# A change to a kernel

A Trainium2 kernel in raw Bass. Each change is traced through the code before it is run; then its result is given, and at the end why.

## The inputs

From the reference program:

~~~python
D_MODEL = 2048
BATCH = 1
SEQ = 256
DEPTH = 1
DEC_BATCH = 8
DEC_SEQ = 1
PAST_LEN = 2048
PAGE_SIZE = 128
F32 = jnp.float32
HEAD_DIM = 128
RET_HEADS = D_MODEL // (2 * HEAD_DIM)
NSA_HEADS = D_MODEL // (2 * HEAD_DIM)
NSA_KV_HEADS = 2
RET_W = RET_HEADS * HEAD_DIM
NSA_W = NSA_HEADS * HEAD_DIM
KV_W = NSA_KV_HEADS * HEAD_DIM
MIX_W = RET_W + NSA_W
RET_CHUNK = 128
RET_ROPE_THETA = 10000.0
ROPE_THETA = 500000.0
ROT_DIM = HEAD_DIM // 4
CMP_BLOCK = 64
SEL_TOPK = 16
WINDOW = 512
WIN_Q_BLOCK = 128
SEL_Q_BLOCK = 64
N_GROUPS = 4
EXPERTS_PER_GROUP = 8
N_EXPERTS = N_GROUPS * EXPERTS_PER_GROUP
EXPERT_TOPK = 2
D_EXPERT = 512
MOE_BLOCK = 128
LN_EPS = 1e-5
GN_EPS = 1e-5
NEG = -1e30
DEEPNORM_ALPHA = (2 * DEPTH) ** 0.25
DEEPNORM_BETA = (8 * DEPTH) ** -0.25
SPLITS = (RET_W, RET_W, RET_W, RET_W, NSA_W, KV_W, KV_W, KV_W, KV_W, KV_W, KV_W, NSA_HEADS * 3)
IN_W = sum(SPLITS)
kernel_name = 'retnet_nsa_hymba_hmoe_deepnorm_step'
~~~

The reference program's inputs, by name, type and shape:

~~~text
x_prompt: float32 [1, 256, 2048]
x_sample: float32 [8, 1, 2048]
cache_cmp_k: float32 [1, 160, 128, 2, 128]
cache_cmp_v: float32 [1, 160, 128, 2, 128]
cache_sel_k: float32 [1, 160, 128, 2, 128]
cache_sel_v: float32 [1, 160, 128, 2, 128]
cache_win_k: float32 [1, 8, 512, 2, 128]
cache_win_v: float32 [1, 8, 512, 2, 128]
state_ret: float32 [1, 8, 8, 128, 128]
page_table: int32 [8, 16]
w_in: float32 [1, 2048, 6680]
w_cmp_k: float32 [1, 64, 128]
w_cmp_v: float32 [1, 64, 128]
ret_gn_g: float32 [1, 1024]
w_o: float32 [1, 2048, 2048]
ln1_g: float32 [1, 2048]
ln1_b: float32 [1, 2048]
w_group: float32 [1, 2048, 4]
b_group: float32 [1, 4]
w_expert: float32 [1, 2048, 32]
b_expert: float32 [1, 32]
w_gate: float32 [1, 32, 2048, 512]
w_up: float32 [1, 32, 2048, 512]
w_down: float32 [1, 32, 512, 2048]
ln2_g: float32 [1, 2048]
ln2_b: float32 [1, 2048]
~~~

## The kernel

This version passes the check below. Parts that the changes do not touch are left out, as marked.

~~~python
from contextlib import ExitStack
import numpy as np
import concourse.bass as bass
from concourse import mybir
F32 = mybir.dt.float32
I32 = mybir.dt.int32
ALU = mybir.AluOpType
F32R = mybir.dt.float32r
ACT = mybir.ActivationFunctionType
AX_X = mybir.AxisListType.X
P = 128
D = 2048
KT = D // P
NP_TOK, NS_TOK = 256, 8
# ... lines 15 to 24 left out
CHUNK = 512
# ... lines 26 to 31 left out
BS = 32
# ... lines 33 to 158 left out
SLOT = 4 * CHUNK
# ... lines 160 to 181 left out
    arena, ps, ft, cst = m.arena, m.ps, m.xt, m.cst
# ... lines 183 to 218 left out
    S = {n: sem(n) for n in names.split()}
# ... lines 220 to 792 left out
def phase_s(nc, block, a, o, m, sem):
    arena, ps, xt, ident, tr = m.arena, m.ps, m.xt, m.cst[:, 0:P], m.s_t
# ... lines 795 to 804 left out
    prob, probw, prob_c = w(2, CHUNK + 4), w(2, P + 4), w(256)
# ... lines 806 to 816 left out
    keys_t = w(2, 5, CHUNK)
# ... lines 818 to 829 left out
    S = {n: sem(n) for n in names.split()}
# ... lines 831 to 961 left out
    def _(v):
# ... lines 963 to 980 left out
        def peaks(h):
            v.wait_ge(S["s_scored"], 8 * h + 8)
            v.scalar_tensor_tensor(prob[:, h, 0:CHUNK].rearrange("p (j k) -> p j k", j=4), ps[:, h, :].rearrange("p (j k) -> p j k", j=4),
# ... lines 984 to 1027 left out
        v.memset(prob[:, :, CHUNK:CHUNK + 4], NEG)
# ... lines 1029 to 1036 left out
        for h in (0, 1):
            v.scalar_tensor_tensor(prob[0:32, h, CHUNK:CHUNK + 4], ps[0:32, 3, 256 + 8 * h:260 + 8 * h], SCALE, s_("mine", 32)[:, 0:4], ALU.mult, ALU.add)
# ... lines 1039 to 1095 left out
    def _(pe):
# ... lines 1097 to 1133 left out
        def turn_probs(h):
# ... lines 1135 to 1138 left out
            pe.transpose(ps[0:4, 3, 128:160], prob[0:32, h, CHUNK:CHUNK + 4], ident[0:32, 0:32])
# ... lines 1140 to 1210 left out
                for h in (0, 1):
                    last = pe.matmul(ps[:, 3, 336 + 33 * h:369 + 33 * h], s_("to_half", 16)[:, h * P:(h + 1) * P], selrow[0:16, :],
                                     start=True, stop=True)
                last.then_inc(S["s_selb"], 1)
            if i == 10:
                turn_peaks(0)
            if i == 11:
                turn_back(0)
            if i == 12:
                totals(0)
            if i == 14:
                turn_probs(0)
        retained(range(0, 6))
        turn_peaks(1)
        values(0)
        turn_back(1)
        values(1)
        totals(1)
        values(2)
        turn_probs(1)
        values(3)
        values(4)
        fold(0)
        values(5)
        retained(range(6, NS_TOK)).then_inc(S["s_or"], 1)
        fold(1)
        values(6)
        pe.wait_ge(S["s_gated"], 1)
        pe.transpose(ps[:, 2, 256:320], o_n[0:64, :], id64).then_inc(S["s_ft"], 1)
        values(7)
        fold(2)
        fold(3).then_inc(S["s_ot"], 1)
def project_in(sp, a, m, n):
    slot = PLACE[n]
    sp.dma_start(view(m.arena, slot * SLOT, KT, P), a["w_o"].rearrange("(k p) n -> p k n", p=P)[:, :, n * P:(n + 1) * P]
                 ).then_inc(m.full[slot], 16)
def phase_m(nc, a, o, m, sem):
    arena, ps, xt = m.arena, m.ps, m.xt
    _, _, (cr, CR) = constants()
    r_ = lambda n, r=P: m.cr[0:r, CR[n][0]:CR[n][0] + CR[n][1]]
    ident = r_("ident")
    ring = view(arena, 0, NSLOT, SLOT)
    h = view(arena, H0, 3, D)
    ht = view(arena, LN0, KT, T)
    sums_y = view(arena, LN0, 2, D)
    w_r = view(arena, WR0, KT, NG + NE)
    n_lg = NG + NE
    lasting = Taker(arena, XT0 - 68, XT0)
    agg, rstd, shift, gb_x = lasting(3, 2), lasting(3), lasting(3), lasting(2, KT)
    code, ov_code, gate_w = lasting(2, 3), lasting(2, 3), lasting(2, 3)
    code_g = lasting(2, 3)
    late = Taker(arena, WR0, XT0 - 452)
    acc_s, ln_rows, same = late(CHUNK), late(2, CHUNK), late(P)
    fin, s_stat, s_mv, s_dev, s_nmean, s_rstd, same_32 = late(2, 4, 6), late(6), late(2), late(1), late(1), late(1), late(BS)
    sm, top = Taker(arena, TMP0, XT0 - 452), Taker(arena, XT0 - 452, XT0 - 68)
    stats = sm(3, KT, 6)
    gb_r, cols = sm(2, KT), sm(2, n_lg)
    spread, lg_t = top(2, n_lg), top(T)
    gb_in = sm(P)
    bias, lg = sm(n_lg), sm(3, n_lg)
    w_beta = view(arena, sm.at, KT, n_lg)
    gm, gs, tm, goh, pg = sm(3), sm(3), sm(3), sm(3, NG), sm(3, NG)
    el, sel = sm(3, NG, EPG), sm(3, EPG)
    em, es, m1, m2 = sm(3), sm(3), sm(3), sm(3)
    oh = [sm(3, EPG), sm(3, EPG)]
    e12 = [sm(3, NG, EPG), sm(3, NG, EPG)]
    both, sums = sm(3, NE), sm(2, NE)
    keys, above, wide, place = sm(NE), sm(NE), sm(NE), sm(NE)
    nb, scan = sm(NE), sm(2, NE)
    rank, ovb, more = sm(2, 3), sm(2, 3), sm(2, 3)
    over_f, order_f = sm(NOVER + 1), sm(NE - N_FIRST)
    hold = Taker(arena, XT0 - 452, XT0 - 68)
    hb, hs = hold(2 * P), hold(2, 2, BS)
    big = Taker(arena, XT0, END)
    xg, xs = big(4, P), big(KT, BS)
    pick, pick_w, pick_1 = big(3, P), big(3, P), big(3, P)
    ye = big(D)
    versus, stepped = view(ye, 0, NE, NE), view(ye, 0, len(STEPS), NE)
    ge, listed = view(ye, 0, NOVER, NE), view(ye, NOVER * NE, NE - N_FIRST, NE)
    at_block, in_block, prod = view(ye, 1536, 3, NE), view(ye, 1632, 3, NE), view(ye, 1728, 2, 3, NE)
# ... lines 1291 to 1297 stand in the diff
    full = m.full
    wg = a["w_gate"].rearrange("e (p k) f -> e p k f", p=P)
    wu = a["w_up"].rearrange("e (p k) f -> e p k f", p=P)
    wd = a["w_down"].rearrange("e (u p j) f -> e u p j f", p=P, j=2)
    n_wo = 16
    final_first = n_wo + 12 * (NE - 1)
    def chunk_slot(e, j):
        return PLACE[(n_wo + 12 * e + j) % NSLOT]
    n_pairs = 6 * NE
    def in_two(u):
        return chunk_slot(u // 6, u % 6 * 2) == NSLOT - 1
    def pair_landed(e, i):
        u = 6 * e + i
        return m.pair_full[u % N_PAIRS], 16 * sum(2 if in_two(v) else 1 for v in range(u % N_PAIRS, u + 1, N_PAIRS))
    def down_landed(e, f):
        if e == NE - 1 and f >= 2:
            return [(m.final_full[f - 2], 16)]
        return [] if f % 2 else [pair_landed(e, 4 + f // 2)]
    def over_pair(j):
        return (("gate", "up")[j // 2 % 2], j // 4 * 2 + j % 2) if j < 8 else ("down", j - 8)
    n_static = n_wo + 12 * NE
    last_use = {PLACE[c % NSLOT]: c for c in range(n_static)}
    by_use = sorted(range(NSLOT), key=lambda s: last_use[s])
    own, spare = by_use[0:5], by_use[5:]
    assert all(last_use[s] < final_first for s in own)
    ln2, squares, centred = [ring[:, s] for s in own[0:2]], ring[:, own[3]], ring[:, own[4]]
    ends = Taker(arena, own[2] * SLOT, (own[2] + 1) * SLOT)
    yq, sel_q = [ends(CHUNK), ends(CHUNK)], [ends(T_WIDE), ends(T_WIDE)]
    shares, total, less, spread_of = ends(2, 8), ends(2, 4), ends(2), ends(2)
    def over_slot(c):
        s = spare[c % len(spare)]
        fills = (s in PLACE[0:n_wo]) + 1 + c // len(spare)
        free = (S["used"], last_use[s] + 1) if c < len(spare) else (S["o_used"], c - len(spare) + 1)
        return s, 16 * fills, free
    position = POSITION
    ends_position = [b + 1 == NB or position[b + 1] != position[b] for b in range(NB)]
    held = [b for b in range(NB) if not ends_position[b]]
    n_units = 9
    final = NB - 1
    assert NB % 4 == 2 and ends_position[final] and ends_position[final - 1]
    def hidden_done(b):
        if b in held:
            return S["d_gu"], held.index(b) + 1
        return S["used"], n_wo + 12 * position[b] + 8
    def down_done(b):
        if b in held:
            return S["d_dn"], held.index(b) + 1
        return S["used"], n_wo + 12 * position[b] + 12
    h_by_k = [h[0:n, t].rearrange("p (k q) -> p k q", k=KT) for t, (_, n) in enumerate(TOK)]
    in_order = lambda t, n: h[0:n, t].rearrange("p (k q) -> p q k", k=KT)
    with nc.Block() as block:
        def extra(eng):
            eng.wait_ge(S["c_idx"], 1)
            return eng.value_load(m.over[0:1, NOVER:NOVER + 1], min_val=0, max_val=NOVER)
        @block.sync
        def _(sp):
            def one_weight(s, eid, j, landed):
                what, i = over_pair(j)
                if what == "down":
                    sp.dma_start(ring[:, s], wd[eid, i // 2, :, i % 2, :]).then_inc(landed, 16)
                else:
                    src = (wg if what == "gate" else wu)[eid, :, 4 * i:4 * i + 4, :]
                    sp.dma_start(ring[:, s].rearrange("p (k f) -> p k f", k=4), src).then_inc(landed, 16)
            def weight_pair(s, eid, i, landed):
                both = view(arena, s * SLOT, 2 * SLOT)
                if i >= 4:
                    sp.dma_start(both.rearrange("p (j f) -> p j f", j=2), wd[eid, i - 4]).then_inc(landed, 16)
                else:
                    src = (wg, wu)[i % 2][eid, :, i // 2 * 8:i // 2 * 8 + 8, :]
                    sp.dma_start(both.rearrange("p (k f) -> p k f", k=8), src).then_inc(landed, 16)
            for c in range(N_EARLY, n_wo):
                project_in(sp, a, m, c)
            for e in range(NE):
                eid = e
                if e == N_FIRST:
                    sp.wait_ge(S["c_order"], 1)
                if e >= N_FIRST:
                    eid = sp.value_load(m.order[0:1, e - N_FIRST:e - N_FIRST + 1], min_val=0, max_val=NE - 1)
                for i in range(6):
                    c, landed = n_wo + 12 * e + 2 * i, pair_landed(e, i)[0]
                    if 6 * e + i == n_pairs - 1:
                        for j in (0, 1):
                            sp.wait_ge(S["used"], c + j - NSLOT + 1)
                            one_weight(chunk_slot(e, 2 * i + j), eid, 2 * i + j, m.final_full[j])
                    elif in_two(6 * e + i):
                        for j in (0, 1):
                            sp.wait_ge(S["used"], c + j - NSLOT + 1)
                            one_weight(chunk_slot(e, 2 * i + j), eid, 2 * i + j, landed)
                    else:
                        sp.wait_ge(S["used"], c + 1 - NSLOT + 1)
                        weight_pair(chunk_slot(e, 2 * i), eid, i, landed)
            for k, name in enumerate(("ln2_g", "ln2_b")):
                sp.wait_ge(S["used"], last_use[own[k]] + 1)
                sp.dma_start(ln2[k], a[name].broadcast_to([P, D])).then_inc(S["f_ln"], 16)
            n_over = extra(sp)
            def over(i):
                with sp.If(n_over > i):
                    eid = sp.value_load(m.over[0:1, i:i + 1], min_val=0, max_val=NE - 1)
                    for j in range(12):
                        s, _, free = over_slot(12 * i + j)
                        sp.wait_ge(*free)
                        one_weight(s, eid, j, full[s])
                    if i + 1 < NOVER:
                        over(i + 1)
            over(0)
            for half in (0, 1):
                sp.wait_ge(S["f_o"], half + 1)
                cols = slice(half * D // 2, (half + 1) * D // 2)
                sp.dma_start(o["y_p"][0, 0:P, cols], sums_y[:, 0, cols]).then_inc(S["f_st"], 16)
            sp.wait_ge(S["f_so"], 1)
            for c in range(4):
                sp.dma_start(o["y_s"].rearrange("a b d -> (a b) d")[:, c * CHUNK:(c + 1) * CHUNK], acc_s[BS * c:BS * c + NS_TOK, :]
                             ).then_inc(S["f_st"], 16)
            sp.wait_ge(S["f_st"], 16 * 8)
# ... lines 1412 to 1424 stand in the diff
            A = nc.scalar
            for part in range(4):
                act.dma_start(ht[:, 4 * part:4 * part + 4, :],
                              a["x_t"].rearrange("p (k t) -> p k t", k=KT)[:, 4 * part:4 * part + 4, :]).then_inc(S[f"c_x{part}"], 16)
                if part == 0:
                    act.dma_start(m.cr, a["const_r"]).then_inc(S["c_in"], 16)
                    act.dma_start(w_r, a["w_r"].rearrange("p (k n) -> p k n", k=KT)).then_inc(S["c_in"], 16)
                    for j, name in enumerate(("ln1_g", "ln1_b")):
                        act.dma_start(gb_in[KT * j:KT * j + KT, :], a[name].rearrange("a (k p) -> (a k) p", p=P)).then_inc(S["c_in"], 16)
                        act.dma_start(gb_x[:, j, :], a[name].rearrange("a (p k) -> p (a k)", p=P)).then_inc(S["c_in"], 16)
                    act.dma_start(bias, a["b_r"].broadcast_to([P, n_lg])).then_inc(S["c_in"], 16)
            for n in range(KT):
                act.wait_ge(S["c_tr"], n + 1)
                if n == KT - 1:
                    act.wait_ge(S["c_lt"], 1)
                    A.copy(lg_t[0:n_lg, :], ps[0:n_lg, 4, 0:T]).then_inc(S["c_lt_in"], 1)
                    act.wait_ge(S["c_stats"], 1)
                eight = slice(n * P // KT, (n + 1) * P // KT)
                for t in (0, 1):
                    A.copy(in_order(t, P)[:, eight, :], ps[:, 2 + n % 2, t * P:(t + 1) * P].rearrange("p (q k) -> p q k", k=KT))
                A.copy(in_order(2, NS_TOK)[:, eight, :], ps[0:NS_TOK, 2 + n % 2, 2 * P:3 * P].rearrange("p (q k) -> p q k", k=KT)).then_inc(S["c_rows_in"], 1)
            act.wait_ge(S["c_mv"], 1)
            A.activation(rstd, agg[:, :, 1], ACT.Sqrt, bias=r_("eps")).then_inc(S["c_std"], 1)
            act.wait_ge(S["c_h"], 1)
            for t, (t0, n) in enumerate(TOK):
                A.activation(h[0:n, t], h[0:n, t], ACT.Identity, bias=shift[0:n, t:t + 1], scale=rstd[0:n, t:t + 1]).then_inc(S["c_h"], 1)
                if t == 0:
                    act.wait_ge(S["c_gx"], 1)
                    A.activation(pg, pg, ACT.Exp).then_inc(S["c_exp"], 1)
            act.wait_ge(S["c_sub"], 1)
            A.activation(m1, m1, ACT.Exp).then_inc(S["c_exp"], 1)
            def gathered(b):
                act.wait_ge(S["d_gath"], b + 1)
                A.copy(xg.rearrange("p k q -> p (k q)"), ps[:, 2, :]).then_inc(S["d_xg"], 1)
            def hidden(b):
                act.wait_ge(*hidden_done(b))
                A.activation(hb[64:P, :], ps[0:64, 0, 0:2 * P], ACT.Silu).then_inc(S["d_sil"], 1)
            def hidden_turned(b):
                act.wait_ge(S["d_ht"], b + 1)
                A.copy(hs.rearrange("p c u s -> p (c u s)"), ps[:, 1, 0:4 * BS]).then_inc(S["d_hs"], 1)
            def gates_turned(n, first, rows):
                act.wait_ge(S["d_turn"], n + 1)
                A.copy(sel_t[first:first + rows, 0:T], ps[0:rows, 5, 0:T]).then_inc(S["d_turned"], 1)
            def outputs(b, first):
                act.wait_ge(*down_done(b))
                for n in range(4):
                    last = A.copy(ye[first:first + BS, n * CHUNK:(n + 1) * CHUNK], ps[BS * n:BS * n + BS, 4, :])
                last.then_inc(S["d_ye"], 1)
            def over(i):
                with act.If(n_over > i):
                    act.wait_ge(S["o_gath"], i + 1)
                    A.copy(xg.rearrange("p k q -> p (k q)"), ps[:, 2, :]).then_inc(S["o_xg"], 1)
                    act.wait_ge(S["o_turn"], i + 1)
                    A.copy(sel_t[64:96, 0:T], ps[0:BS, 5, 0:T]).then_inc(S["o_turned"], 1)
                    act.wait_ge(S["o_used"], 12 * i + 8)
                    A.activation(hb[64:P, :], ps[0:64, 0, 0:2 * P], ACT.Silu).then_inc(S["o_sil"], 1)
                    act.wait_ge(S["o_ht"], i + 1)
                    A.copy(hs.rearrange("p c u s -> p (c u s)"), ps[:, 1, 0:4 * BS]).then_inc(S["o_hs"], 1)
                    act.wait_ge(S["o_used"], 12 * i + 12)
                    for n in range(4):
                        last = A.copy(ye[64:96, n * CHUNK:(n + 1) * CHUNK], ps[BS * n:BS * n + BS, 4, :])
                    last.then_inc(S["o_ye"], 1)
                    if i + 1 < NOVER:
                        over(i + 1)
            gathered(0)
            for b in range(NB):
                if b == HOIST:
                    n_over = extra(act)
                if b == final:
                    act.wait_ge(S["d_turn"], N_GROUP)
                    A.copy(sel_q[0][:, 0:T], ps[:, 5, 0:T])
                    A.copy(sel_q[1][:, 0:T], ps[:, 6, 0:T]).then_inc(S["d_turned"], 1)
                hidden(b)
                if b + 1 < NB:
                    gathered(b + 1)
                hidden_turned(b)
                if b % 4 == 1 and b < final:
                    gates_turned(b // 4, 0, P)
                if b == 0:
                    act.wait_ge(S["c_idx"], 1)
                if b < final - 1:
                    outputs(b, BS * (b % 4))
                elif b < final:
                    act.wait_ge(*down_done(b))
                    A.copy(yq[0], ps[:, 4, :]).then_inc(S["d_ye"], 1)
# ... lines 1510 to 1513 left out
            def totals(t):
                for c in range(4):
                    chunk = slice(c * CHUNK, (c + 1) * CHUNK)
# ... lines 1517 to 1541 left out
        def _(v):
# ... lines 1543 to 1562 left out
            for n in range(KT):
# ... lines 1564 to 1567 left out
                v.wait_ge(S["used"], n + 1)
# ... lines 1569 to 1647 left out
            v.tensor_tensor(pick_f, pick_wf, pick_1f, ALU.add).then_inc(S["d_sel"], 1)
# ... lines 1649 to 1657 left out
            def select(of, first, at, n, over=None):
# ... lines 1659 to 1678 left out
                last.then_inc(S["d_sel" if over is None else "o_sel"], 1)
# ... lines 1680 to 1685 left out
            def turned(b):
                v.wait_ge(S["d_xt"], b + 1)
                v.tensor_tensor(xs_4, turned_rows, per_row[0], ALU.mult).then_inc(S["d_xm"], 1)
                v.wait_ge(S["d_xm"], b + 1)
                v.tensor_tensor(xs_4, xs_4, per_row[1], ALU.add).then_inc(S["d_xs"], 1)
            def hidden(b):
                v.wait_ge(S["d_sil"], b + 1)
                v.tensor_tensor(hb[64:P, :], hb[64:P, :], ps[64:P, 0, 0:2 * P], ALU.mult).then_inc(S["d_hb"], 1)
            def add_unit(u):
                if u < 8:
                    out = sums_y[:, u // 4, u % 4 * CHUNK:(u % 4 + 1) * CHUNK]
# ... lines 1697 to 1699 left out
            def add_outputs(n):
                for u in range(n_units):
                    v.wait_ge(S["d_comb"], n_units * n + u + 1)
                    add_unit(u).then_inc(S["d_add"], 1)
            def own_added():
                for t in (0, 1):
                    v.wait_ge(S["d_pair"], t + 1)
                    for c in range(4):
                        out = sums_y[:, t, c * CHUNK:(c + 1) * CHUNK]
# ... lines 1709 to 1711 left out
            def residual(c):
                chunk = slice(c * CHUNK, (c + 1) * CHUNK)
                v.wait_ge(S["d_spread"], c + 1)
                for t, (_, n) in enumerate(TOK):
                    R = slice(0, n) if t < 2 else slice(BS * c, BS * c + n)
                    out = sums_y[R, t, chunk] if t < 2 else acc_s[R]
                    some = in_order(t, n)[:, c * CHUNK // KT:(c + 1) * CHUNK // KT, :]
# ... lines 1719 to 1721 left out
                last.then_inc(S["d_ln_free"], 1)
# ... lines 1723 to 1773 left out
            v.sem_inc(S["d_ln_free"], 1)
# ... lines 1775 to 1794 left out
            for b in range(NB):
# ... lines 1796 to 1799 left out
                if b == final:
                    v.wait_ge(S["d_ye"], final)
# ... lines 1802 to 1809 left out
                if b % 4 == 2 and b // 4 + 1 < N_GROUP:
                    v.wait_ge(S["d_turn"], b // 4 + 1)
# ... lines 1812 to 1829 left out
            for c in range(4):
                chunk = slice(c * CHUNK, (c + 1) * CHUNK)
# ... lines 1832 to 1842 left out
            done.link(v.scalar_tensor_tensor(acc_s, acc_s, s_nmean, ln_rows[:, 0, :], ALU.add, ALU.mult))
            v.scalar_tensor_tensor(acc_s, acc_s, s_rstd, ln_rows[:, 1, :], ALU.mult, ALU.add).then_inc(S["f_so"], 1)
            normed(1)
        @block.tensor
        def _(pe):
            def spare_products(count):
                for _ in range(count):
                    pe.matmul(ps[:, 7, :], ident, m.cr[:, 0:CHUNK], start=True, stop=True)
# ... lines 1851 to 1869 left out
            for n in range(KT):
# ... lines 1871 to 1883 left out
                last.then_inc(S["used"], 1)
# ... lines 1885 to 1916 left out
            def hidden(slots, landed, release, freed, between=None):
                for i in range(4):
# ... lines 1919 to 1923 left out
                    for kk in range(4):
                        k = 4 * i + kk
                        for q in range(4):
                            s, at = slots[first + 2 * (q // 2)], kk * CHUNK + q % 2 * (CHUNK // 2)
                            last = pe.matmul(ps[BS * q:BS * q + BS, 0, 0:CHUNK // 2], xs[:, kk * 4 + i, :], ring[:, s, at:at + CHUNK // 2],
# ... lines 1929 to 1938 left out
            def down(slots, landed, release, freed):
                for f in range(4):
                    for full_sem, filled in landed[f]:
                        pe.wait_ge(full_sem, filled)
                    for n in range(4):
                        last = pe.matmul(ps[BS * n:BS * n + BS, 4, :], hs[:, f % 2, f // 2, :], ring[:, slots[f], n * CHUNK:(n + 1) * CHUNK],
# ... lines 1945 to 1948 left out
            def unit(u, rows, bank):
                if u < 8:
                    t0, n = TOK[u // 4]
                    return pe.matmul(ps[:, bank, :], sel_t[rows, t0:t0 + n], ye[rows, u % 4 * CHUNK:(u % 4 + 1) * CHUNK], start=True, stop=True)
                for c in range(4):
                    last = pe.matmul(ps[BS * c:BS * c + BS, bank, :], sel_t[rows, 2 * P:T_WIDE], ye[rows, c * CHUNK:(c + 1) * CHUNK],
                                     start=True, stop=True)
                return last
            def combine(n, n_ye, n_turned, rows):
                pe.wait_ge(S["d_ye"], n_ye)
                pe.wait_ge(S["d_turned"], n_turned)
                if n == 0:
                    pe.wait_ge(S["d_ln_free"], 5)
                for u in range(n_units):
                    if n_units * n + u >= 3:
                        pe.wait_ge(S["d_add"], n_units * n + u - 2)
                    unit(u, rows, 5 + u % 3).then_inc(S["d_comb"], 1)
            def spread(c):
                pe.wait_ge(S["d_ln"], 128)
                if c:
                    pe.wait_ge(S["d_ln_free"], c + 1)
                row = slice(BS * c, BS * c + 1)
                for j in (0, 1):
                    last = pe.matmul(ps[:, 6 + j, :], r_("ones")[row, :], ln_rows[row, j, :], start=True, stop=True)
                last.then_inc(S["d_spread"], 1)
# ... lines 1974 to 1982 left out
            def own_sums(i):
                if i < 3:
                    pe.wait_ge(S["d_ye"], final)
                    pe.wait_ge(S["d_turned"], N_GROUP)
# ... lines 1987 to 2023 left out
            pe.wait_ge(S["d_sel"], 1)
            pe.wait_ge(S["c_h"], 4)
            gather(0).then_inc(S["d_gath"], 1)
            pe.wait_ge(S["d_xg"], 1)
            turn().then_inc(S["d_xt"], 1)
            for b in range(NB):
# ... lines 2030 to 2034 left out
                if b == final:
                    pe.wait_ge(S["d_add"], n_units * (N_GROUP - 1))
                    repeat_gates(0, 5)
                    repeat_gates(BS, 6).then_inc(S["d_turn"], 1)
                pe.wait_ge(S["d_xs"], b + 1)
                if b:
                    pe.wait_ge(S["d_hb"], b)
                last = hidden(slots[0:8], [landed[0:2], [], landed[2:4], []], release, S["used"],
                              own_sums if b == final else
                              (lambda i: combine(b // 4 - 1, b, b // 4, slice(0, P)) if i == 2 else None) if b % 4 == 0 and b else None)
                if not release:
                    last.then_inc(S["d_gu"], 1)
                if b + 1 < NB:
                    if (b + 1) % 4 == 0:
                        pe.wait_ge(S["d_sel"], (b + 1) // 4 + 2)
                    if b + 1 == N_FIRST:
                        pe.wait_ge(S["d_sel"], 2)
                    gather(BS * ((b + 1) % 4)).then_inc(S["d_gath"], 1)
                pe.wait_ge(S["d_hb"], b + 1)
                turn_hidden().then_inc(S["d_ht"], 1)
                if b + 1 < NB:
                    pe.wait_ge(S["d_xg"], b + 2)
                    turn().then_inc(S["d_xt"], 1)
                if b % 4 == 1 and b < final:
                    if b > 4:
                        pe.wait_ge(S["d_add"], n_units * (b // 4))
                    turn_gates(0, P).then_inc(S["d_turn"], 1)
                pe.wait_ge(S["d_hs"], b + 1)
                if b:
                    pe.wait_ge(S["d_ye"], b)
                last = down(slots[8:12], [down_landed(position[b], f) for f in range(4)], release, S["used"])
                if not release:
                    last.then_inc(S["d_dn"], 1)
                if b < 4:
                    spread(b)
            def last_sums():
                pe.wait_ge(S["f_y"], 1)
                def second_sum(c):
                    pe.matmul(ps[:, SUM_BANK + c, :], ident, sums_y[:, 1, c * CHUNK:(c + 1) * CHUNK], start=True, stop=False)
# ... lines 2074 to 2098 left out
        m.arena = ctx.enter_context(nc.sbuf_tensor("arena", [P, END], F32))
# ... lines 2100 to 2175 left out
~~~

## The check

Each version is built for the chip and then run in the instruction-level simulator with its race detector on. The run must end, and the outputs must be finite and agree with the reference within bounds. A version can fail by a data race, a semaphore race, a deadlock, NaN or inf, wrong values, a read of memory that it has not written, or a refusal by the build. The simulator fills memory that was never written with NaN and refuses most reads of bytes that still belong to an earlier tile.

## Change 1, to the kernel above

~~~diff
--- before.py
+++ after.py
@@ -1291,7 +1291,7 @@
     sel_t = m.sel_t
     names = (
         "c_in c_x0 c_x1 c_x2 c_x3 c_gbt c_gw c_cols c_spread c_hp c_tr c_stats c_rows_in c_lt c_lt_in c_mv c_std c_h c_lg c_gx c_sub c_exp c_e c_cum c_order c_idx "
-        "used d_sel d_gath d_xg d_xt d_xm d_xs d_gu d_sil d_hb d_ht d_hs d_dn d_ye d_turn d_turned d_comb d_add d_ln d_spread d_ln_free "
+        "used d_ln_zero d_sel d_gath d_xg d_xt d_xm d_xs d_gu d_sil d_hb d_ht d_hs d_dn d_ye d_turn d_turned d_comb d_add d_ln d_spread d_ln_free "
         "d_pair d_paired o_code o_eq o_sel o_gath o_xg o_xt o_xm o_xs o_sil o_hb o_ht o_hs o_ye o_turn o_turned o_comb o_add o_used "
         "f_ln f_lnq f_y f_comb f_add f_total f_less f_sq f_std f_rs f_smv f_mean f_dev f_var f_sstd f_sub f_o f_so f_st ")
     S = {n: sem(n) for n in names.split()}
@@ -1412,13 +1412,15 @@
         @block.gpsimd
         def _(pool):
             pool.wait_ge(S["d_ln_free"], 1)
+            pool.memset(ln_rows, 0.0).then_inc(S["d_ln_zero"], 1)
+            pool.wait_ge(S["d_ln_zero"], 1)
             for j, name in enumerate(("ln1_g", "ln1_b")):
                 for c in range(4):
                     pool.dma_start(ln_rows[BS * c:BS * c + 1, j, :], a[name][:, c * CHUNK:(c + 1) * CHUNK]).then_inc(S["d_ln"], 16)
             pool.wait_ge(S["d_ln_free"], 5)
             for j, name in enumerate(("ln2_g", "ln2_b")):
                 for c in range(4):
-                    pool.dma_start(ln_rows[BS * c:BS * c + BS, j, :], a[name][:, c * CHUNK:(c + 1) * CHUNK].broadcast_to([BS, CHUNK])
+                    pool.dma_start(ln_rows[BS * c:BS * c + NS_TOK, j, :], a[name][:, c * CHUNK:(c + 1) * CHUNK].broadcast_to([NS_TOK, CHUNK])
                                    ).then_inc(S["f_lnq"], 16)
         @block.scalar
         def _(act):
~~~

### Trace

1. Hunks, in order.
 - The names string gains `d_ln_zero`, one more semaphore made by `sem(n)`.
 - In the gpsimd block, `pool.memset(ln_rows, 0.0)` and a wait on its semaphore are added between the `d_ln_free` wait and the first eight DMAs. The buffer is `ln_rows`, [128, 2, 512] fp32 in SBUF.
 - The `ln2_g`/`ln2_b` DMAs now fill `BS * c:BS * c + NS_TOK`, 8 rows per group instead of 32, with the source broadcast to 8.

2. Operands and names. The memset writes SBUF only, which GPSIMD may do. For c=3, j=1 the DMA destination is rows 96:104, [8, 512], and the source is `[:, 1536:2048].broadcast_to([8, 512])`, so the shapes agree. The name `d_ln_zero` is in the list before `S[...]` uses it. The four strings now hold 26 + 22 + 20 + 19 = 87 names. The chip has 256 semaphores per core; how `sem` shares them with the other phases is left out, so a total cannot be formed.

3. Does the Pool order its own two writers of row 0? The memset increments `d_ln_zero` by 1 on completion, and `pool.wait_ge(S["d_ln_zero"], 1)` stands before the first DMA is issued. There is one increment, one wait and one pass of the code. The Trainium skill's GPSIMD Engine Reference says consecutive Pool instructions do not order the cores, and that a wait on the completion semaphore does; the code has that wait. The semaphore has no second incrementer in the printed lines.

4. Does the memset overwrite live data of an older tile? `late` starts at `WR0`, where `w_r` also lies: `acc_s` covers floats 0..511, `ln_rows` 512..1535, and `w_r` is 16 × 36 = 576 floats, so its last 64 are under `ln_rows`. Scratch from `TMP0` probably lies there too, though that constant is left out. The old DMAs wrote all 1024 columns in rows 0, 32, 64 and 96 behind the same `pool.wait_ge(S["d_ln_free"], 1)`. The memset covers the same columns in all 128 rows. The DMAs visible here fill tiles from row 0 (`w_r` and `bias` on 128 rows, `gb_in[KT * j:KT * j + KT, :]` on rows 0..31). `w_r`, `bias` and `gb_in` are routing inputs. The release `v.sem_inc(S["d_ln_free"], 1)` is printed, but the vector lines before it are not. A tile whose rows avoid 0, 32, 64 and 96 and that lives past the release is not shown.

5. First use of the rows. The eight DMAs add 8 × 16 = 128 to `d_ln`; PE `spread(0)` waits 128, then reads row 0; `spread(3)` waits for `d_ln_free` 4 and reads row 96. Each matmul takes exactly one row, `ln_rows[row, j, :]`, landed after the memset. The zeros in other rows are not read there.

6. Is the second refill ordered? `residual(c)` waits for `d_spread` c+1 and increments `d_ln_free`: 1 from `sem_inc`, then 2, 3, 4, 5. The Pool waits for 5, by which time the PE has read rows 0, 32, 64 and 96 and the first DMAs have landed. Rows 1..7 of each group were last written by the memset, whose completion the Pool already waited for. The count on `f_lnq` stays 8 × 16 = 128, whatever the row count, so a hidden wait on it still sees the same value.

7. Who fills rows 8..31 of each group before the last reads? `v.scalar_tensor_tensor(acc_s, acc_s, s_nmean, ln_rows[:, 0, :], ALU.add, ALU.mult)` reads all 128 rows, and so does the one with `ln_rows[:, 1, :]`. Without the memset these 96 rows could be stale or unwritten. With it, both halves j=0 and j=1 hold 0.0 there. The order runs memset, `d_ln_zero` wait, DMAs, `d_ln`, PE, `d_spread`, and residual on the vector engine; the last reads come after the residuals on that same engine. The `f_lnq` wait for rows 0..7 lies in lines left out and is not altered.

8. Values. In rows 8..31 the result is (acc + nmean)·0, then ·rstd + 0, which is 0 for finite inputs. The store takes `acc_s[BS * c:BS * c + NS_TOK, :]`, rows 0..7, 32..39, 64..71 and 96..103, and those get true `ln2` values from the 8-row DMAs. No printed line after the store reads the zero rows.

9. Could the added wait close a cycle? The memset needs only `d_ln_free` ≥ 1, which the vector engine posts before its block loop. PE `combine(0)` needs `d_ln_free` 5, reached through `d_ln` and the four spreads, issued for b = 0..3 before b = 4. The memset adds delay and no dependence back.

10. Weighing. No fault is found on printed lines. The riskiest new access is the all-row memset over the old scratch; the line that closes it is `pool.wait_ge(S["d_ln_free"], 1)`, which guarded the same columns already. What remains is a hidden tile in other rows, or the semaphore total. The forecast is a pass.

Verdict before the run: it passes the check (chance of passing: 88 in 100).

### Result

The version passed the check. It also gave the right result on a Trainium2 chip.

## Why change 1 passed

A near version read memory that it had not written, or went out of bounds:

~~~text
RuntimeError: Attempt to read data for sbuf tensor arena (id: 7) accessed memory that's partially uninitialized
~~~

From that version to this one:

~~~diff
--- before.py
+++ after.py
@@ -1292,5 +1292,5 @@
     names = (
         "c_in c_x0 c_x1 c_x2 c_x3 c_gbt c_gw c_cols c_spread c_hp c_tr c_stats c_rows_in c_lt c_lt_in c_mv c_std c_h c_lg c_gx c_sub c_exp c_e c_cum c_order c_idx "
-        "used d_sel d_gath d_xg d_xt d_xm d_xs d_gu d_sil d_hb d_ht d_hs d_dn d_ye d_turn d_turned d_comb d_add d_ln d_spread d_ln_free "
+        "used d_ln_zero d_sel d_gath d_xg d_xt d_xm d_xs d_gu d_sil d_hb d_ht d_hs d_dn d_ye d_turn d_turned d_comb d_add d_ln d_spread d_ln_free "
         "d_pair d_paired o_code o_eq o_sel o_gath o_xg o_xt o_xm o_xs o_sil o_hb o_ht o_hs o_ye o_turn o_turned o_comb o_add o_used "
         "f_ln f_lnq f_y f_comb f_add f_total f_less f_sq f_std f_rs f_smv f_mean f_dev f_var f_sstd f_sub f_o f_so f_st ")
@@ -1413,4 +1413,6 @@
         def _(pool):
             pool.wait_ge(S["d_ln_free"], 1)
+            pool.memset(ln_rows, 0.0).then_inc(S["d_ln_zero"], 1)
+            pool.wait_ge(S["d_ln_zero"], 1)
             for j, name in enumerate(("ln1_g", "ln1_b")):
                 for c in range(4):
~~~

The partial fill is the weak place. The new `ln2` DMAs write 8 rows of each 32-row group, yet `v.scalar_tensor_tensor(acc_s, acc_s, s_nmean, ln_rows[:, 0, :], ALU.add, ALU.mult)` and the next line, with `ln_rows[:, 1, :]`, read all 128 rows. The other 96 rows depend on `pool.memset(ln_rows, 0.0)`, which covers both halves. The first eight DMAs write only rows 0, 32, 64 and 96.

The near version has the 8-row DMAs and no memset. Its message, a read of `arena` that is "partially uninitialized", fits: rows 8 to 31 of each group get no `ln_rows` write. The message does not name the instruction; the first of these two reads is likely. The deciding rule, that every byte such a vector instruction reads must have been written, comes from the check and the message.

In the passing kernel `broadcast_to([BS, CHUNK])` filled all 4 × 32 rows. Here `pool.wait_ge(S["d_ln_zero"], 1)` also keeps the memset from landing over the gains that the DMAs write. The Trainium skill's GPSIMD Engine Reference ties completion of a writing instruction to data landed in SBUF. The `d_ln` and `d_spread` chain then carries that order to the vector engine. The extra rows are never stored, since the store takes `acc_s[BS * c:BS * c + NS_TOK, :]`. The version also gave the right result on the chip.

The trace in hindsight. The forecast was right. Step 7 decided it: it found the 96 rows that only the memset fills and matched them to the full-height reads. Step 8 showed that they are not stored. Recounted: 26 + 22 + 20 + 19 = 87 names, 16 × 36 = 576 floats of `w_r`, 8 × 16 = 128 on `d_ln`. Step 4 rested on left-out vector lines for old tiles in the other rows, step 6 and step 7 on an unprinted `f_lnq` wait, step 8 on the extra rows of `acc_s` being finite, and step 2 could not total the semaphores. The pass settles the build's semaphore space and shows no fault from the others in the simulator; the chip result was right too.

To carry over. When a DMA is narrowed to the rows that matter while its reader keeps the full partition range, count the rows no longer filled. Name their writer, and check that a completion wait orders it before the DMAs into the same tile and before the read.
